# Two-layer transformer trunk with pooling, attention and gated linear attention branches

A Trainium2 kernel in Tile, and a series of changes to it. Each change is traced through the code, then its result is given.

The kernel keeps 256 tokens of width 1024 in two `h` tiles and runs `DEPTH` = 2 layers, each with a normalised mixing stage of three gated branches, an output projection, a feed-forward stage and a per-layer embedding stage. Most weights arrive by DMA into `raw` tiles, are split into `hi` and `lo` halves by ScalarE and VectorE, and feed TensorE groups that accumulate in `ps` tiles of one PSUM bank each. The branches are generators such as `att_gen` and `gla_gen`; each is started once its projections exist and is run to its end by `finish` before its results are used. `gla_gen` cuts the tokens into four chunks of 64, builds masked in-chunk products and three running states, and adds the state product to each later chunk. The framework derives the waits between engines from the tiles that each instruction reads and writes, and hands out slots per tag, with 47 for tag `w` and 8 for `ps`.

## The inputs

The reference program's inputs, by name, type and shape:

~~~text
x: float32 [1, 256, 1024]
p: float32 [2, 1, 256, 256]
positions: int32 [1, 256]
norm_mix: float32 [2, 1024]
w_in: float32 [2, 1024, 6440]
pool_w: float32 [2, 4, 128, 128]
pool_scale: float32 [2, 512]
cmp_pos_k: float32 [2, 32, 64]
cmp_w_k: float32 [2, 2048, 64]
cmp_pos_v: float32 [2, 32, 64]
cmp_w_v: float32 [2, 2048, 64]
gla_w_gate: float32 [2, 16, 256]
gla_b_gate: float32 [2, 256]
gla_norm: float32 [2, 128]
w_branch: float32 [2, 3, 512, 1024]
w_out: float32 [2, 1024, 1024]
norm_ffn: float32 [2, 1024]
w_ff1: float32 [2, 1024, 4096]
w_ff2: float32 [2, 4096, 1024]
norm_ple: float32 [2, 1024]
w_ple_gate: float32 [2, 1024, 1024]
w_ple_proj: float32 [2, 256, 1024]
norm_final: float32 [1024]
~~~

## The kernel

This version passes the check below. Parts that the changes do not touch are left out, as marked.

~~~python
import numpy as np
import concourse.bass as bass
import concourse.tile as tile
from concourse import mybir
F32 = mybir.dt.float32
F32R = mybir.dt.float32r
I32 = mybir.dt.int32
U32 = mybir.dt.uint32
AF = mybir.ActivationFunctionType
ALU = mybir.AluOpType
AX = mybir.AxisListType
PSUM = bass.MemoryType.PSUM
D = 1024
DEPTH = 2
EPS = 1e-6
NEG = -3.0e38
TAU_INV = 1.0 / 16.0
MAGIC = float(0x5F3759DF + 0x40000000 - 0x400000)
TWO_PI = 6.283185307179586
POOL_WINDOWS = (2, 4, 8, 16)
C_U, C_Q, C_KV, C_QK, C_V, C_AR, C_GM = 0, 512, 1024, 1816, 2328, 2840, 3368
K_ID, K_CAUS, K_GLA, K_CMP, K_SEL, K_INV, K_N = 0, 128, 256, 384, 416, 418, 426
RAW_BUFS = 3
HL_BUFS = 8
W_BUFS = 47
PREP_AHEAD = 5
LOAD_AHEAD = 4
LAST = 256
SEQ = "baqkvGuHIghi"
def _two_pi_parts():
    parts, rest = [], TWO_PI
    for lsb in (6, 15, 24):
        q = np.floor(rest * 2.0 ** lsb) / 2.0 ** lsb
        parts.append(float(q))
        rest -= q
    parts.append(float(np.float32(rest)))
    return parts
def shape_constants():
    c = np.zeros((128, K_N), np.float32)
    r = np.arange(128)
    c[:, K_ID:K_ID + 128] = np.eye(128)
    c[:, K_CAUS:K_CAUS + 128] = np.where(r[None, :] <= r[:, None], 0.0, NEG)
    c[:, K_GLA:K_GLA + 128] = (r[:, None] <= r[None, :]) & (r[:, None] // 64 == r[None, :] // 64)
    n = np.arange(16)
    for t in range(2):
        ok = (n[None, :] < 15) & (16 * n[None, :] + 31 <= t * 128 + r[:, None])
        c[:, K_CMP + 16 * t:K_CMP + 16 * (t + 1)] = np.where(ok, 0.0, NEG)
    c[r, K_SEL + (r // 16) % 2] = 1.0
    c[:, K_INV:K_INV + 8] = np.power(np.float32(500000.0), -np.arange(8, dtype=np.float32) * np.float32(0.125))
    s = np.arange(256)
    m = np.zeros((4, 256, 256), np.float32)
    for k, w in enumerate(POOL_WINDOWS):
        cnt = np.minimum(s + 1, w).astype(np.float32)
        band = (s[:, None] <= s[None, :]) & (s[:, None] > s[None, :] - w)
        m[k] = band.astype(np.float32) / cnt[None, :] - np.eye(256, dtype=np.float32)
    pm = np.zeros((128, 3, 4, 128), np.float32)
    for k in range(4):
        pm[:, 0, k] = m[k][:128, :128]
        pm[:, 1, k] = m[k][:128, 128:]
        pm[:, 2, k] = m[k][128:, 128:]
    return c, np.ascontiguousarray(pm)
class Unit:
    def __init__(self, src, slots=4, cols=512):
        self.src, self.slots, self.cols = src, slots, cols
        self.raw = None
        self.half = {}
class Group:
    quiet = False
    def __init__(self, unit, pairs, acc, first, last, post=None, cols=None):
        self.unit, self.pairs, self.acc, self.cols = unit, pairs, acc, cols or slice(0, unit.cols)
        self.first, self.last, self.post = first, last, post
class Columns:
    def __init__(self, unit, c, rhs, acc, first, last, post=None):
        self.unit, self.c, self.rhs, self.acc, self.first, self.last, self.post = unit, c, rhs, acc, first, last, post
class Hook:
    def __init__(self, fn):
        self.fn = fn
class Box:
    pass
def trunk(tc, x, p, positions, norm_mix, w_in, pool_w, pool_scale, cmp_pos_k, cmp_w_k, cmp_pos_v,
          cmp_w_v, gla_w_gate, gla_b_gate, gla_norm, w_branch, w_out, norm_ffn, w_ff1, w_ff2,
          norm_ple, w_ple_gate, w_ple_proj, norm_final, cst, pmat, out):
    nc = tc.nc
    mm = nc.tensor.matmul
    act = nc.scalar.activation
    tt = nc.vector.tensor_tensor
    ts = nc.vector.tensor_scalar
    stt = nc.vector.scalar_tensor_tensor
    from contextlib import ExitStack
    es = ExitStack()
    with es:
        cp = es.enter_context(tc.tile_pool(name="cp", bufs=1))
        wp = es.enter_context(tc.tile_pool(name="wp", bufs=W_BUFS))
        rp = es.enter_context(tc.tile_pool(name="rp", bufs=RAW_BUFS))
        hp = es.enter_context(tc.tile_pool(name="hp", bufs=HL_BUFS))
        gp = es.enter_context(tc.tile_pool(name="gp", bufs=1))
        sp = es.enter_context(tc.tile_pool(name="sp", bufs=2))
        pp = es.enter_context(tc.tile_pool(name="pp", bufs=8, space=PSUM))
        es.enter_context(tc.manual_schedule())
        serial = [0]
        def nm(s):
            serial[0] += 1
            return f"{s}{serial[0]}"
        def wt(dt=F32):
            return wp.tile([128, 512], dt, tag="w", name=nm("w"))
        def ps():
            return pp.tile([128, 512], F32, tag="ps", name=nm("ps"))
        def small(n, tag, bufs=2, dt=F32):
            return sp.tile([128, n], dt, tag=tag, name=nm(tag), bufs=bufs)
        load = nc.sync.dma_start
        h = [cp.tile([128, D], F32, name=f"h{t}") for t in range(2)]
        con = cp.tile([128, K_N], F32, name="con")
# ... lines 113 to 115 left out
        rst = cp.tile([128, 512], F32, name="rst")
        cols = cp.tile([128, 108], F32, name="cols")
        mixg = cp.tile([128, 16], F32, name="mixg")
        rope = cp.tile([128, 2, 2, 8], F32, name="rope")
        kbd = cp.tile([128, 32], F32, name="kbd")
        kbs = cp.tile([128, 64], F32R, name="kbs")
        final_gain = gp.tile([128, D], F32, name="final_gain")
        def gain(key, k):
            kind, i = key
            c = 8 * i + k
            return mixg[:, c:c + 1] if kind == "mix" else cols[:, {"ffn": 76, "ple": 92}[kind] + c:][:, 0:1]
        def prefetch(u):
            u.raw = rp.tile([128, u.slots, u.cols], F32, tag="raw", name=nm("raw"))
            if isinstance(u.src, list):
                for part, src in u.src:
                    load(u.raw[part], src)
            else:
                load(u.raw, u.src)
        def high(u, i):
            a, b = 2 * i, min(2 * i + 2, u.slots)
            hi = hp.tile([128, b - a, u.cols], F32R, tag="hi", name=nm("hi"))
            lo = hp.tile([128, b - a, u.cols], F32R, tag="lo", name=nm("lo"))
            act(hi, u.raw[:, a:b, :], AF.Copy)
            u.half[i] = (hi, lo)
        def low(u, i):
            a, b = 2 * i, min(2 * i + 2, u.slots)
            hi, lo = u.half[i]
            tt(lo, u.raw[:, a:b, :], hi.bitcast(F32), op=ALU.subtract)
        def newton(y, nh, tmp, engine=None, wide=False):
            ts(y.bitcast(I32), nh.bitcast(I32), 1, None, op0=ALU.logical_shift_right)
            ts(y.bitcast(I32), y.bitcast(I32), -1, MAGIC, op0=ALU.mult, op1=ALU.add)
            for _ in range(3):
# ... lines 148 to 152 left out
                if wide:
                    tt(tmp, y, y, op=ALU.mult)
                    tt(tmp, tmp, nh, op=ALU.mult)
                else:
                    stt(tmp, y, nh, y, op0=ALU.mult, op1=ALU.mult)
                stt(y, tmp, 1.5, y, op0=ALU.add, op1=ALU.mult)
        def square_half(s, t, c):
            junk = wt()
            act(junk, h[t][:, c * 512:(c + 1) * 512], AF.Square, scale=1.0 / 32, accum_out=s[:, c:c + 1])
            if c == 0:
                ts(s[:, 2:3], s[:, 0:1], EPS, None, op0=ALU.add)
        def rstd(s):
            ts(s[:, 3:4], s[:, 1:2], s[:, 2:3], -0.5, op0=ALU.add, op1=ALU.mult)
            newton(s[:, 4:5], s[:, 3:4], s[:, 5:6])
        def split_t(src, scale=1.0):
            q = ps()
            for k in range(4):
                nc.tensor.transpose(q[:, k * 128:(k + 1) * 128], src[:, k * 128:(k + 1) * 128], ident)
            return split(q, scale)
        def split(q, scale=1.0):
            hi, lo = wt(F32R), wt(F32R)
            act(hi, q, AF.Copy, scale=scale)
            if scale == 1.0:
                tt(lo, q, hi.bitcast(F32), op=ALU.subtract)
            else:
                stt(lo, q, scale, hi.bitcast(F32), op0=ALU.mult, op1=ALU.subtract)
            return hi, lo
        aT = {}
        rms, half_rms = {}, {}
        def turned(t, c):
            q = ps()
            for k in range(4):
                nc.tensor.transpose(q[:, k * 128:(k + 1) * 128], h[t][:, c * 512 + k * 128:c * 512 + (k + 1) * 128], ident)
            return q
        def gained(q, key, c, out):
            for part in range(2):
                for k in range(4):
                    src, g = q[:, k * 128:(k + 1) * 128], gain(key, 4 * c + k)
                    if part == 0:
                        act(out(0, k), src, AF.Copy, scale=g)
                    else:
                        stt(out(1, k), src, g, out(0, k).bitcast(F32), op0=ALU.mult, op1=ALU.subtract)
        def norm_t(t, key, cs=(0, 1), early=()):
            for c in cs:
                parts = wt(F32R), wt(F32R)
                aT.setdefault((key, t), []).append(parts)
                gained(early[0] if early else turned(t, c), key, c, lambda part, k: parts[part][:, k * 128:(k + 1) * 128])
        def norm_x(t, key, X):
            for c in range(2):
                gained(turned(t, c), key, c,
                       lambda part, k: X[4 * c + k][:, (2 * part + t) * 128:(2 * part + t + 1) * 128])
        def norm_s(t, key):
            s = small(8, "st", 6)
            for c in range(2):
                square_half(s, t, c)
            rstd(s)
            if key[0] == "ffn":
                tt(s[:, 6:7], s[:, 4:5], s[:, 4:5], op=ALU.mult)
            else:
                ts(s[:, 6:7], s[:, 4:5], 0.5, None, op0=ALU.mult)
            rms[key, t] = s[:, 4:5]
            half_rms[key, t] = s[:, 6:7]
        def lhs_of(parts, k):
            hi, lo = parts[k // 4]
            s = slice((k % 4) * 128, (k % 4) * 128 + 128)
            return hi[:, s], lo[:, s]
        sides = []
        def start(name, gen):
            sides.append([name, gen, 0])
# ... lines 222 to 233 left out
        def finish(name):
            for s in list(sides):
                if s[0] == name:
                    for _ in s[1]:
                        pass
                    sides.remove(s)
        items = []
        units = []
        def unit(src, slots=4, cols_=512):
            return Unit(src, slots, cols_)
        def col_unit(w, r0, c0, n):
            return unit(w[r0:r0 + 512, c0:c0 + n].rearrange("(k p) n -> p k n", p=128), 4, n)
        def rows_of(key):
            return lambda t, k: lhs_of(aT[key, t], k)
# ... lines 248 to 269 left out
            def nearest(dst, src):
                ts(dst, src, 1.0 / TWO_PI, big, op0=ALU.mult, op1=ALU.add)
                ts(dst, dst, big, None, op0=ALU.subtract)
            def less(k, part):
                stt(r, k, -part, r, op0=ALU.mult, op1=ALU.add)
# ... lines 275 to 296 left out
        def rotate(xv, t):
            tmp = wt().rearrange("p (a n c j) -> p a n c j", a=4, n=8, c=2)
            xr = xv[:, :, 0:16].rearrange("p n (c j) -> p n c j", c=2)
            for a in range(2):
                tt(tmp[:, a], xr, rope[:, t, a][:, None, None, :].to_broadcast([128, 8, 2, 8]), op=ALU.mult)
            tt(xr[:, :, 0], tmp[:, 0, :, 0], tmp[:, 1, :, 1], op=ALU.subtract)
            tt(xr[:, :, 1], tmp[:, 0, :, 1], tmp[:, 1, :, 0], op=ALU.add)
        def pool_gen(L, i):
# ... lines 305 to 325 left out
            for t in range(2):
                q = ps()
                for g in range(4):
                    o = (g % 2) * 256 + t * 128
                    mm(q[:, g * 128:(g + 1) * 128], pw[:, g * 128:(g + 1) * 128], pooled[g // 2][:, o:o + 128],
                       start=True, stop=True)
                s = wt()
                sc = cols[:, i * 4:(i + 1) * 4][:, :, None].to_broadcast([128, 4, 128])
                tt(s.rearrange("p (g n) -> p g n", g=4), q.rearrange("p (g n) -> p g n", g=4), sc, op=ALU.mult)
                L.yA.append([split(s)])
                yield 4
        def att_gen(L, i):
# ... lines 338 to 343 left out
            for t in range(2):
                nc.gpsimd.memset(pbd[t], 0.0)
            kz = [(wt(F32R), wt(F32R)) for _ in range(2)]
            for g in range(2):
                for part in kz[g]:
                    nc.gpsimd.memset(part[(1 - g) * 64:(2 - g) * 64].bitcast(F32), 0.0)
            yield 2
            xs = [wt() for _ in range(2)]
            xv = [xt.rearrange("p (l v g n) -> p l v g n", l=8, v=2, g=2) for xt in xs]
            for a in range(2):
                nc.gpsimd.memset(xv[a][:, :, :, :, 15:16], 0.0)
            for kv in range(2):
                src = (L.k, L.v)[kv]
# ... lines 357 to 363 left out
                for r in range(2):
                    P = slice(64 * r, 64 * r + 64)
                    for a in range(2):
                        pos = cols[P, c + 8 * a:c + 8 * a + 8][:, None, None, :].to_broadcast([64, 2, 15, 8])
                        tt(xv[a][P, :, kv, :, 0:15].rearrange("p l g n -> p g n l"), qv[P, :, a:a + 15, :, r], pos,
                           op=ALU.add)
                yield 1
# ... lines 371 to 382 left out
            for g in range(2):
                G = slice(g * 64, g * 64 + 64)
                act(kz[g][0][G], q[G], AF.Copy)
                tt(kz[g][1][G], q[G], kz[g][0][G].bitcast(F32), op=ALU.subtract)
            yield 1
            q = ps()
            for l in range(16):
                mm(q[:, 0:64], wkv[l // 4][:, l % 4, :], xs[l // 8][:, (l % 8) * 64:(l % 8 + 1) * 64],
                   start=(l == 0), stop=(l == 15))
            nc.vector.tensor_copy(kbd[0:64, 0:16], q[0:64, 0:16])
            kk = small(16, "kk", 1)
            nc.vector.tensor_copy(kk[0:64], q[0:64, 16:32])
            vT = small(128, "vT", 1)
            nc.vector.tensor_copy(vT[64:128].rearrange("p (i e) -> p i e", i=4),
                                  q[64:128, 32:64][:, None, :].to_broadcast([64, 4, 32]))
            yield 1
            q = ps()
            nc.tensor.transpose(q[:, 0:64], vT[64:128, :], ident[64:128, 64:128])
            q2 = ps()
            mm(q2[64:128, 0:16], ident[0:64, 0:64], kk[0:64], start=True, stop=True)
            nc.vector.tensor_copy(kbd[64:128, 16:32], q2[64:128, 0:16])
            for part in range(2):
                dst = kbs[:, part * 32:(part + 1) * 32]
                if part == 0:
                    nc.vector.tensor_copy(dst, kbd)
                else:
                    tt(dst, kbd, kbs[:, 0:32].bitcast(F32), op=ALU.subtract)
            vbd = small(128, "vbd", 1)
            tt(vbd.rearrange("p (n d) -> p n d", n=2), q[:, 0:64][:, None, :].to_broadcast([128, 2, 64]),
               con[:, K_SEL:K_SEL + 2][:, :, None].to_broadcast([128, 2, 64]), op=ALU.mult)
            yield 2
            sums = [small(16, "sums", 2) for _ in range(2)]
            def weigh(ev, sm, th):
                ts(sm, sm, 1e-30, None, op0=ALU.max)
                nc.vector.reciprocal(sm, sm)
                stt(sm, th, 1.0, sm, op0=ALU.add, op1=ALU.mult)
                tt(ev, ev, sm[..., None].to_broadcast(list(ev.shape)), op=ALU.mult)
            ce = []
            for t in range(2):
                q = ps()
                for a in range(4):
                    A, o = slice(a * 128, (a + 1) * 128), q[:, a * 32:(a + 1) * 32]
                    mm(o, qT[t][0][:, A], kbs[:, 0:32], start=True, stop=False)
                    mm(o, qT[t][0][:, A], kbs[:, 32:64], start=False, stop=False)
                    mm(o, qT[t][1][:, A], kbs[:, 0:32], start=False, stop=True)
                e = small(128, "ce", 2)
                ev = e.rearrange("p (n c) -> p n c", n=8)
                tt(ev, q[:, 0:128].rearrange("p (n c) -> p n c", n=8),
                   con[:, K_CMP + 16 * t:K_CMP + 16 * (t + 1)][:, None, :].to_broadcast([128, 8, 16]), op=ALU.add)
                mx = small(8, "cmx", 2)
                nc.vector.tensor_reduce(mx, ev, axis=AX.X, op=ALU.max)
                ts(mx, mx, 0.5 * NEG, None, op0=ALU.max)
                tt(ev, ev, mx[:, :, None].to_broadcast([128, 8, 16]), op=ALU.subtract)
                act(e, e, AF.Exp)
                sm = small(8, "csm", 2)
                nc.vector.tensor_reduce(sm, ev, axis=AX.X, op=ALU.add)
                weigh(e.rearrange("p (i g c) -> p i g c", i=4, g=2), sm.rearrange("p (i g) -> p i g", i=4),
                      L.gate[t].rearrange("p (g i j) -> p i g j", g=2, j=3)[:, :, :, 0])
# ... lines 441 to 447 left out
            for t in range(2):
                for a in range(4):
                    nc.vector.tensor_copy(pbd[t][32 * a:32 * a + 32, a * 128:(a + 1) * 128],
                                          q[32 * a:32 * a + 32, t * 128:(t + 1) * 128])
                yield 1
# ... lines 453 to 455 left out
            def scores(n):
                t, g, hs = work[n]
                nk = 128 * (t + 1)
                q = ps()
                for a, hd in enumerate(hs):
                    o = q[:, a * 256:(a + 1) * 256].rearrange("p (b k) -> p b k", b=2) if t == 0 else q
                    A = slice(hd * 128, (hd + 1) * 128)
                    kh, kl = (k.rearrange("p (b k) -> p b k", b=2)[:, :, 0:128] if t == 0 else k for k in kz[g])
                    mm(o, qT[t][0][:, A], kh, start=True, stop=False)
                    mm(o, qT[t][0][:, A], kl, start=False, stop=False)
                    mm(o, qT[t][1][:, A], kh, start=False, stop=True)
                na = 512 // nk
                qv = q.rearrange("p (a k) -> p a k", a=na)
                dv = qv[:, :, nk - 128:nk]
                tt(dv, dv, causal[:, None, :].to_broadcast([128, na, 128]), op=ALU.add)
                mx = small(4, "mx", 4)
                nc.vector.tensor_reduce(mx[:, 0:na], qv, axis=AX.X, op=ALU.max, negate=True)
                e = wt()
                c = (g * 4 + hs[0]) * 2
                for a in range(na):
                    act(e[:, a * nk:(a + 1) * nk], q[:, a * nk:(a + 1) * nk], AF.Exp, bias=mx[:, a:a + 1],
                        accum_out=sums[t][:, c + a:c + a + 1])
                th = L.gate[t].rearrange("p (n j) -> p n j", j=3)[:, g * 4 + hs[0]:g * 4 + hs[-1] + 1, 1:3]
                weigh(e.rearrange("p (n b k) -> p n b k", n=len(hs), b=2),
                      sums[t][:, c:c + na].rearrange("p (n b) -> p n b", b=2), th)
                st[n] = e
            def turn(n):
                e = st[n]
                q = ps()
                for a in range(4):
                    nc.tensor.transpose(q[:, a * 128:(a + 1) * 128], e[:, a * 128:(a + 1) * 128], ident)
                s = wt()
                if n % 2:
                    act(s, q, AF.Copy)
                else:
                    nc.vector.tensor_copy(s, q)
                st[n] = s
            L.yB = []
            def mix(n):
                t, _, hs = work[n]
                if n in (0, 4):
                    oT.append(ps())
                    mm(oT[t], vbd, pbd[t], start=True, stop=False)
                o = oT[t][:, hs[0] * 128:(hs[-1] + 1) * 128]
                end = n + 2 == len(work) or work[n + 2][0] != t
                for br in range(2):
                    for b in range(t + 1):
                        for g in range(2):
                            G = slice(g * 64, (g + 1) * 64)
                            s = st[n + g].rearrange("p (n b k) -> p n b k", b=2, k=128)
                            rhs = s[:, :, br] if t == 0 else s[:, br, b]
                            mm(o[G].rearrange("p (n k) -> p n k", k=128) if t == 0 else o[G],
                               L.v[b][:, 256 + br * 128 + g * 64:256 + br * 128 + (g + 1) * 64], rhs,
                               start=False, stop=end and br == 1 and b == t)
                st[n] = st[n + 1] = None
                if end:
                    L.yB.append([split(oT[t], 0.5)])
            la, lb = 2, 4
            for n in range(len(work) + lb + 1):
                if n > lb and (n - lb) % 2:
                    mix(n - lb - 1)
                if la <= n < len(work) + la:
                    turn(n - la)
                if n < len(work):
                    scores(n)
                yield 3
        def gla_gen(L, i):
            wg, al = small(256, "wg", 1), small(256, "al", 1)
            nc.gpsimd.memset(wg, 0.0)
            nc.gpsimd.memset(al, 0.0)
            load(wg[0:16], gla_w_gate[i])
            gn = small(128, "gn", 1)
            load(gn, gla_norm[i].partition_broadcast(128))
            AT = []
            for t in range(2):
                a = wt()
                nc.gpsimd.memset(a, 0.0)
                AT.append(a)
            q = ps()
            for t in range(2):
                nc.tensor.transpose(q[0:16, t * 128:(t + 1) * 128], L.a[t], ident)
            nc.vector.tensor_copy(al[0:16], q[0:16, 0:256])
            yield 2
            q = ps()
            for b in range(2):
                mm(q[:, b * 256:(b + 1) * 256], wg[:, b * 128:(b + 1) * 128], al, start=True, stop=True)
            z = wt()
            for b in range(2):
                ts(z[:, b * 256:(b + 1) * 256], q[:, b * 256:(b + 1) * 256], cols[:, 8 + 2 * i + b:9 + 2 * i + b], None,
                   op0=ALU.add)
            e = wt()
            act(e, z, AF.Abs)
            act(e, e, AF.Exp, scale=-1.0)
            act(e, e, AF.Ln, bias=1.0)
            stt(z, z, 0.0, e, op0=ALU.min, op1=ALU.subtract)
            cs = wt()
            nc.vector.tensor_tensor_scan(cs, rst, z, 0.0, op0=ALU.mult, op1=ALU.add)
            yield 6
            csv = cs.rearrange("p (c n) -> p c n", n=64)
            dd = wt()
            tt(dd.rearrange("p (c n) -> p c n", n=64), csv[:, :, 63:64].to_broadcast([128, 8, 64]), csv, op=ALU.subtract)
            e1, e2 = wt(), wt()
            act(e1, cs, AF.Exp, scale=TAU_INV)
            act(e2, cs, AF.Exp, scale=-TAU_INV)
            act(dd, dd, AF.Exp, scale=TAU_INV)
            bl = small(8, "bl", 1)
            act(bl, csv[:, :, 63], AF.Exp, scale=TAU_INV)
            yield 6
            qs, kt = wt(), wt()
            k_s = [wt() for _ in range(2)]
            for par in range(2):
                nc.gpsimd.memset(k_s[par][(1 - par) * 64:(2 - par) * 64], 0.0)
            for half in range(2):
                q = ps()
                for b in range(2):
                    for t in range(2):
                        c = half * 256 + b * 128
                        nc.tensor.transpose(q[:, b * 256 + t * 128:b * 256 + (t + 1) * 128], L.qk[t][:, c:c + 128], ident)
                if half == 0:
                    stt(qs, q, 0.125, e1, op0=ALU.mult, op1=ALU.mult)
                else:
                    for par in range(2):
                        B = slice(par * 64, par * 64 + 64)
                        tt(k_s[par][B], q[B], e2[B], op=ALU.mult)
                    tt(kt, q, dd, op=ALU.mult)
                yield 2
            yield 4
            q = ps()
            for t in range(2):
                for b in range(2):
                    nc.tensor.transpose(q[:, t * 256 + b * 128:t * 256 + (b + 1) * 128],
                                        kt[:, b * 256 + t * 128:b * 256 + (t + 1) * 128], ident)
            ktt = wt()
            nc.vector.tensor_copy(ktt, q)
            yield 5
            for par in range(2):
                q = ps()
                for t in range(2):
                    for b in range(2):
                        c = b * 256 + t * 128
                        o = (t * 2 + b) * 128
                        mm(q[:, o:o + 128], k_s[par][:, c:c + 128], qs[:, c:c + 128], start=True, stop=True)
                nc.vector.copy_predicated(AT[par].rearrange("p (n k) -> p n k", n=4),
                                          glam[:, None, :].to_broadcast([128, 4, 128]),
                                          q.rearrange("p (n k) -> p n k", n=4))
                yield 6
            state = [wt() for _ in range(3)]
            for c in range(3):
                nc.gpsimd.memset(state[c], 0.0)
            q = [ps(), ps()]
            for c in range(3):
                t, R = c // 2, slice((c % 2) * 64, (c % 2) * 64 + 64)
                for hd in range(4):
                    o = c // 2 * 256 + hd // 2 * 128
                    mm(q[c % 2][(hd % 2) * 64:(hd % 2) * 64 + 64, o:o + 128],
                       ktt[R, t * 256 + hd * 64:t * 256 + (hd + 1) * 64], L.vg[t][R, hd * 128:(hd + 1) * 128],
                       start=True, stop=True)
            for c in range(3):
                for hd in range(4):
                    b = hd // 2
                    B = slice((hd % 2) * 64, (hd % 2) * 64 + 64)
                    V = slice(hd * 128, (hd + 1) * 128)
                    u = q[c % 2][B, c // 2 * 256 + b * 128:c // 2 * 256 + b * 128 + 128]
                    if c == 0:
                        nc.vector.tensor_copy(state[0][B, V], u)
                    else:
                        stt(state[c][B, V], state[c - 1][B, V], bl[B, b * 4 + c:b * 4 + c + 1], u,
                            op0=ALU.mult, op1=ALU.add)
                yield 1
            yield 2
            gss = small(32, "gss", 1)
            os_ = []
            for t in range(2):
                q = ps()
                for hd in range(4):
                    V = slice(hd * 128, (hd + 1) * 128)
                    b = hd // 2
                    A = AT[hd % 2][:, (t * 2 + b) * 128:(t * 2 + b + 1) * 128]
                    for c in range(2):
                        mm(q[c * 64:c * 64 + 64, V], A[:, c * 64:c * 64 + 64], L.vg[t][:, V], start=True, stop=(2 * t + c == 0))
                    for c in range(2):
                        if 2 * t + c > 0:
                            mm(q[c * 64:c * 64 + 64, V], qs[:, b * 256 + t * 128 + c * 64:b * 256 + t * 128 + c * 64 + 64],
                               state[2 * t + c - 1][:, V], start=False, stop=True)
                sq = wt()
                act(sq, q, AF.Square)
                nc.vector.tensor_reduce(gss[:, t * 4:(t + 1) * 4], sq.rearrange("p (n d) -> p n d", n=4), axis=AX.X, op=ALU.add)
                os_.append(q)
                yield 2
            g0, g1, g2, g3 = (gss[:, a * 8:(a + 1) * 8] for a in range(4))
            ts(g0, g0, 1.0 / 128, EPS, op0=ALU.mult, op1=ALU.add)
            ts(g1, g0, -0.5, None, op0=ALU.mult)
            newton(g2, g1, g3, wide=True)
            ys = []
            for t in range(2):
                wv_ = L.rw[t].rearrange("p (n d) -> p n d", n=4)
                stt(wv_, wv_, rms[("mix", i), t], gn[:, None, :].to_broadcast([128, 4, 128]), op0=ALU.mult, op1=ALU.mult)
                y = wt()
                for hd in range(4):
                    V = slice(hd * 128, (hd + 1) * 128)
                    stt(y[:, V], os_[t][:, V], g2[:, t * 4 + hd:t * 4 + hd + 1], L.rw[t][:, V], op0=ALU.mult, op1=ALU.mult)
                ys.append(y)
                yield 1
            L.yC = []
            for t in range(2):
                L.yC.append([split_t(ys[t], 0.5)])
                yield 3
        def emb_gen(L, i):
            s = wt()
            load(s.rearrange("q (t c) -> q t c", t=2), p[i, 0].rearrange("(t q) c -> q t c", q=128))
            yield 5
            q = ps()
            for t in range(2):
                for k in range(2):
                    c = slice(t * 256 + k * 128, t * 256 + (k + 1) * 128)
                    nc.tensor.transpose(q[:, c], s[:, c], ident)
            L.pT = split(q)
        def layer(i):
            L = Box()
            L.u, L.q, L.k, L.v, L.gate = [None] * 2, [None] * 2, [None] * 2, [None] * 2, [None] * 2
            L.a, L.rw, L.qk, L.vg = [None] * 2, [None] * 2, [None] * 2, [None] * 2
            L.T = {}
            L.f = {}
            kmix, kffn, kple = ("mix", i), ("ffn", i), ("ple", i)
            def hook(fn, *a):
                items.append(Hook(lambda: fn(*a)))
            def two(w, c0, n=512):
                return [col_unit(w, 0, c0, n), col_unit(w, 512, c0, n)]
            def post_q(t, q):
                s = wt()
                act(s.rearrange("p (i g d) -> p g i d", i=4, g=2), q.rearrange("p (g i d) -> p g i d", i=4, g=2), AF.Copy,
                    scale=rms[kmix, t])
                L.q[t] = s
            def post_kv1(t, q):
                L.k[t], L.v[t] = wt(), wt()
                for dst, c, e in ((L.k[t], 0, act), (L.v[t], 128, None)):
                    o4 = dst[:, 0:256].rearrange("p (g u d) -> p g u d", g=2, u=2)
                    i4 = q[:, c:c + 128].rearrange("p (g d) -> p g d", g=2)[:, :, None, :].to_broadcast([128, 2, 2, 64])
                    if e is act:
                        act(o4, i4, AF.Copy, scale=rms[kmix, t])
                        act(dst[:, 256:384], q[:, c + 256:c + 384], AF.Copy, scale=rms[kmix, t])
                    else:
                        ts(o4, i4, rms[kmix, t], None, op0=ALU.mult)
                        ts(dst[:, 256:384], q[:, c + 256:c + 384], rms[kmix, t], None, op0=ALU.mult)
            def post_kv2(t, q):
                act(L.k[t][:, 384:512], q[:, 0:128], AF.Copy, scale=rms[kmix, t])
                ts(L.v[t][:, 384:512], q[:, 128:256], rms[kmix, t], None, op0=ALU.mult)
                finish("rope")
                L.gate[t] = small(24, "gate", 2)
                act(L.gate[t], q[:, 256:280], AF.Tanh, scale=half_rms[kmix, t])
                rotate(L.q[t].rearrange("p (n d) -> p n d", n=8), t)
                rotate(L.k[t].rearrange("p (n d) -> p n d", n=8), t)
                if t == 1:
                    start("att", att_gen(L, i))
            def post_u(t, q):
                L.u[t] = wt()
                act(L.u[t], q, AF.Copy, scale=rms[kmix, t])
                if t == 1:
                    start("pool", pool_gen(L, i))
            got = set()
            def ready(c, t):
                got.add((c, t))
                if len(got) == 8:
                    start("gla", gla_gen(L, i))
            def post_ar1(t, q):
                L.a[t] = small(16, "a", 2)
                ts(L.a[t], q[:, 0:16], rms[kmix, t], None, op0=ALU.mult)
                L.rw[t] = L.rw[t] or wt()
                act(L.rw[t][:, 0:248], q[:, 16:264], AF.Tanh, scale=half_rms[kmix, t])
                stt(L.rw[t][:, 0:248], L.rw[t][:, 0:248], 1.0, q[:, 16:264], op0=ALU.add, op1=ALU.mult)
                ready("a", t)
            def post_ar2(t, q):
                L.rw[t] = L.rw[t] or wt()
                act(L.rw[t][:, 248:512], q[:, 0:264], AF.Tanh, scale=half_rms[kmix, t])
                stt(L.rw[t][:, 248:512], L.rw[t][:, 248:512], 1.0, q[:, 0:264], op0=ALU.add, op1=ALU.mult)
                ready("b", t)
            def post_qk(t, q):
                L.qk[t] = wt()
                ts(L.qk[t], q, rms[kmix, t], None, op0=ALU.mult)
                ready("q", t)
            def post_v(t, q):
                L.vg[t] = wt()
                act(L.vg[t], q, AF.Copy, scale=rms[kmix, t])
                ready("v", t)
            def post_gm(br, n):
                def f(t, q):
                    L.T[br, t, n] = wt()
                    act(L.T[br, t, n], q, AF.Tanh, scale=half_rms[kmix, t])
                return f
# ... lines 745 to 747 left out
            if i == 0:
# ... lines 749 to 751 left out
                first = cq[0][0]
                items.append(Group(first.unit, first.pairs[:3], first.acc, True, False))
                items[-1].quiet = True
                hook(norm_t, 1, kmix, (0,))
                hook(norm_t, 0, kmix, (1,), early)
                items.append(Group(first.unit, first.pairs[3:], first.acc, False, False))
                items.append(cq[1][0])
                hook(lambda: need(units[1], 1))
# ... lines 760 to 766 left out
                cq[1] = []
            else:
                items.append(cq[0][0])
                hook(norm_s, 0, kmix)
# ... lines 771 to 781 left out
            def feed(c):
                c0, n, post = feeds[c]
                for gs in chunk(kmix, two(wi, c0, n), post, n):
                    items.extend(gs)
            def gm(br, ns=(0, 1)):
                for n in ns:
                    for gs in chunk(kmix, two(wi, C_GM + br * D + n * 512), post_gm(br, n)):
                        items.extend(gs)
            def branch(br, name, attr, first, ns=(0, 1)):
                for n in ns:
                    if br == 1:
                        wr = w_branch[i, br][:, n * 512:(n + 1) * 512].rearrange("(g i d) n -> g d i n", g=2, i=4)
                        u = unit([(slice(g * 64, g * 64 + 64), wr[g]) for g in range(2)])
                    else:
                        u = col_unit(w_branch[i, br], 0, n * 512, 512)
                    for t in range(2):
                        box = Box()
                        def post(t=t, n=n, box=box):
                            T = L.T[br, t, n]
                            stt(T, T, 1.0, box.ps, op0=ALU.add, op1=ALU.mult)
                            if first:
                                L.T["m", t, n] = T
                            else:
                                m = L.T["m", t, n]
                                tt(m, m, T, op=ALU.add)
                        pairs = [(s, (lambda t=t, s=s: lhs_of(getattr(L, attr)[t], s))) for s in range(4)]
                        items.append(Group(u, pairs, (box, 512), True, True, post))
            for c in SEQ:
                if c in feeds:
# ... lines 811 to 813 left out
                elif c == "g":
                    hook(finish, "pool")
                    branch(0, "pool", "yA", True)
                elif c == "h":
                    hook(finish, "att")
                    branch(1, "att", "yB", False)
                elif c == "i":
                    hook(finish, "gla")
                    branch(2, "gla", "yC", False)
            hook(finish, "emb")
            L.mT = {}
            def merge_t(n, t):
                L.mT[t, n] = split_t(L.T["m", t, n], 0.5)
            wu = {(kh, n): col_unit(w_out[i], kh * 512, n * 512, 512) for kh in range(2) for n in range(2)}
            wbox = {(t, n): Box() for t in range(2) for n in range(2)}
            def out_group(kh, t, n):
                pairs = [(s, (lambda s=s: (L.mT[t, kh][0][:, s * 128:(s + 1) * 128],
                                           L.mT[t, kh][1][:, s * 128:(s + 1) * 128]))) for s in range(4)]
                def post():
                    hv = h[t][:, n * 512:(n + 1) * 512]
                    tt(hv, wbox[t, n].ps, hv, op=ALU.add)
                items.append(Group(wu[kh, n], pairs, (wbox[t, n], 512), kh == 0, kh == 1, post if kh == 1 else None))
            tail = items.pop()
# ... lines 837 to 851 left out
            X = []
# ... lines 853 to 861 left out
                    def post(t=t, n=n, box=box):
                        L.pw[t, n] = wt()
                        act(L.pw[t, n], box.ps, AF.Copy, scale=0.5)
# ... lines 865 to 888 left out
            def ff2_group(j, t, n, u):
                def lhs(s):
                    o = s % 2 * 256 + t * 128
                    hi, lo = L.f[j, s // 2]
                    return hi[:, o:o + 128], lo[:, o:o + 128]
                def post():
                    hv = h[t][:, n * 512:(n + 1) * 512]
                    stt(hv, ybox[t, n].ps, half_rms[kffn, t], hv, op0=ALU.mult, op1=ALU.add)
                items.append(Group(u, [(s, (lambda s=s: lhs(s))) for s in range(4)], (ybox[t, n], 512), j == 0, j == 7,
                                   post if j == 7 else None))
# ... lines 899 to 913 left out
            def post_g(n):
                def f(t, q):
                    s = wt()
                    act(s, q, AF.Tanh, scale=half_rms[kple, t])
                    stt(s, s, 1.0, L.pw[t, n], op0=ALU.add, op1=ALU.mult)
                    hv = h[t][:, n * 512:(n + 1) * 512]
                    tt(hv, hv, s, op=ALU.add)
                return f
# ... lines 922 to 1008 left out
        def raw_free():
            if loaded < RAW_BUFS:
                return True
            u = units[loaded - RAW_BUFS]
            return n_lo > where[id(u), u.slots // 2 - 1]
        def fetch(n):
            nonlocal loaded
            while loaded < min(len(units), n + LOAD_AHEAD + 1) and raw_free():
                prefetch(units[loaded])
                loaded += 1
        def next_low():
            nonlocal n_lo
            if n_lo < n_hi:
                low(*halves[n_lo])
                n_lo += 1
        def next_high(n):
            nonlocal n_hi, live
            if n_hi < len(halves) and live < HL_BUFS:
                u = halves[n_hi][0]
                if place[id(u)] < loaded and place[id(u)] <= n + PREP_AHEAD:
                    high(*halves[n_hi])
                    n_hi += 1
                    live += 1
        def step(n):
            next_low()
            next_high(n)
            fetch(n)
        def need(u, i):
            while n_lo <= where[id(u), i]:
                fetch(place[id(u)])
                next_high(place[id(u)])
                next_low()
# ... lines 1041 to 1043 left out
        u0.raw = rp.tile([128, 4, 512], F32, tag="raw", name=nm("raw"))
        u1 = units[1]
        u1.raw = rp.tile([128, 4, 512], F32, tag="raw", name=nm("raw"))
        def rows_in(t, c):
            load(h[t][:, c * 512:(c + 1) * 512], x[0, t * 128:(t + 1) * 128, c * 512:(c + 1) * 512])
        def half_in(u, c):
            load(u.raw[:, 2 * c:2 * c + 2, :], u.src[:, 2 * c:2 * c + 2, :])
# ... lines 1051 to 1079 left out
        def late_start():
            q = ps()
            nc.tensor.transpose(q[:, 0:108], rows[0:108, 0:128], ident[0:108, 0:108])
            nc.vector.tensor_copy(cols, q[:, 0:108])
            start("rope", rope_setup())
# ... lines 1085 to 1127 left out
_INS = ["x", "p", "positions", "norm_mix", "w_in", "pool_w", "pool_scale", "cmp_pos_k", "cmp_w_k", "cmp_pos_v",
        "cmp_w_v", "gla_w_gate", "gla_b_gate", "gla_norm", "w_branch", "w_out", "norm_ffn", "w_ff1", "w_ff2",
        "norm_ple", "w_ple_gate", "w_ple_proj", "norm_final"]
def kernel(**inputs):
# ... lines 1132 to 1137 left out
    args = [nc.dram_tensor(n, a.shape, mybir.dt.from_np(a.dtype), kind="ExternalInput").ap() for n, a in arrays.items()]
    res = nc.dram_tensor("out_h", (1, 256, D), F32, kind="ExternalOutput").ap()
# ... lines 1140 to 1144 left out
~~~

## The check

Each version is built for the chip and then run in the instruction-level simulator with its race detector on. The run must end, and the outputs must be finite and agree with the reference within bounds. A version can fail by a data race (a PSUM bank conflict among them), a semaphore race, a deadlock, NaN or inf, wrong values, a read of memory that it has not written, or a refusal by the build. The simulator fills memory that was never written with NaN and refuses most reads of bytes that still belong to an earlier tile. Tile gives a tile its slot at its first write; tiles of one tag take their slots in the order in which the code first writes them, while other ready work may be reordered; a deadlock over slots is found when the kernel is built.

## Change 1, to the kernel above

~~~diff
--- before.py
+++ after.py
@@ -606,8 +606,8 @@
             for c in range(3):
                 t, R = c // 2, slice((c % 2) * 64, (c % 2) * 64 + 64)
                 for hd in range(4):
-                    o = c // 2 * 256 + hd // 2 * 128
-                    mm(q[c % 2][(hd % 2) * 64:(hd % 2) * 64 + 64, o:o + 128],
+                    o = c % 2 * 256 + hd // 2 * 128
+                    mm(q[c // 2][(hd % 2) * 64:(hd % 2) * 64 + 64, o:o + 128],
                        ktt[R, t * 256 + hd * 64:t * 256 + (hd + 1) * 64], L.vg[t][R, hd * 128:(hd + 1) * 128],
                        start=True, stop=True)
             for c in range(3):
~~~

The change makes the state matmuls write chunk `c` to `q[c // 2]` at column offset `c % 2 * 256`, and leaves the expression for `u` alone. Two things are to be checked: whether matmuls on the lower and upper rows of `ktt` never write one PSUM bank at the same time, and whether `u` reads for each `c` the columns which that chunk's matmuls wrote.

A tile from `ps()` has 512 float32 columns, which is one 2 KiB bank. With `o = c % 2 * 256 + hd // 2 * 128` and `q[c // 2]`, chunk 0 fills columns 0 to 255 of `q[0]` and chunk 1 fills columns 256 to 511 of that same bank. Chunk 0's stationary operand is on rows 0 to 63 of `ktt`, chunk 1's on rows 64 to 127: two row tiles. `c` = 0, `hd` = 2 writes partitions 0 to 63 at columns 128 to 255; two matmuls later `c` = 1, `hd` = 0 writes those partitions at columns 256 to 383.

The loop body holds only `mm` calls, issued back to back. In the Trainium skill, the TensorE page lets matmuls of different row tiles overlap, and the PSUM page leaves it to software to keep them off one bank and quadrant. Disjoint columns do not separate them, so this is a data race.

The columns are wrong as well: `u` for `c` = 1 reads chunk 2's product in `q[1]`, and for `c` = 2 chunk 1's in `q[0]`. Those reads come after the colliding writes.

Verdict: it fails with a data race.

Result: the version failed with a data race.

~~~text
PsumBankConflict: PSUM bank conflict (core 0): PE WRITE(ps350_1719) and the earlier PE WRITE(ps350_1719) both use PSUM bank 2, partitions 0-31, and nothing orders them: the earlier instruction is PE instruction #790 and engine PE is only synchronized with PE instructions through #732. PSUM collision: two Tensor Engine matmuls from different row tiles (stationary operands at SBUF partitions 0 and 64, tiling mode 64x64) write the same PSUM bank quadrant (partitions 0-63 and 0-63) without ordering. The PE array runs different row tiles of one tiling mode concurrently; on trn2 this is NRT error 1004 (PSUM_COLLISION) at 4 or more fp32 columns per matmul and silently wrong sums at 1-2 columns. Order the two with a semaphore wait, or put them on different banks. (neuron-cc's scheduler fences such pairs, in a pass concourse does not run; Tile serializes the accesses to each PSUM bank.)
[cut]
~~~

## Change 2, to the kernel above

~~~diff
--- before.py
+++ after.py
@@ -520,9 +520,7 @@
                     scores(n)
                 yield 3
         def gla_gen(L, i):
-            wg, al = small(256, "wg", 1), small(256, "al", 1)
-            nc.gpsimd.memset(wg, 0.0)
-            nc.gpsimd.memset(al, 0.0)
+            wg = small(256, "wg", 1)
             load(wg[0:16], gla_w_gate[i])
             gn = small(128, "gn", 1)
             load(gn, gla_norm[i].partition_broadcast(128))
@@ -534,11 +532,12 @@
             q = ps()
             for t in range(2):
                 nc.tensor.transpose(q[0:16, t * 128:(t + 1) * 128], L.a[t], ident)
+            al = small(256, "al", 1)
             nc.vector.tensor_copy(al[0:16], q[0:16, 0:256])
             yield 2
             q = ps()
             for b in range(2):
-                mm(q[:, b * 256:(b + 1) * 256], wg[:, b * 128:(b + 1) * 128], al, start=True, stop=True)
+                mm(q[:, b * 256:(b + 1) * 256], wg[0:16, b * 128:(b + 1) * 128], al[0:16], start=True, stop=True)
             z = wt()
             for b in range(2):
                 ts(z[:, b * 256:(b + 1) * 256], q[:, b * 256:(b + 1) * 256], cols[:, 8 + 2 * i + b:9 + 2 * i + b], None,
@@ -561,10 +560,7 @@
             bl = small(8, "bl", 1)
             act(bl, csv[:, :, 63], AF.Exp, scale=TAU_INV)
             yield 6
-            qs, kt = wt(), wt()
-            k_s = [wt() for _ in range(2)]
-            for par in range(2):
-                nc.gpsimd.memset(k_s[par][(1 - par) * 64:(2 - par) * 64], 0.0)
+            qs, k_s, kt = wt(), wt(), wt()
             for half in range(2):
                 q = ps()
                 for b in range(2):
@@ -574,9 +570,7 @@
                 if half == 0:
                     stt(qs, q, 0.125, e1, op0=ALU.mult, op1=ALU.mult)
                 else:
-                    for par in range(2):
-                        B = slice(par * 64, par * 64 + 64)
-                        tt(k_s[par][B], q[B], e2[B], op=ALU.mult)
+                    tt(k_s, q, e2, op=ALU.mult)
                     tt(kt, q, dd, op=ALU.mult)
                 yield 2
             yield 4
@@ -589,12 +583,13 @@
             nc.vector.tensor_copy(ktt, q)
             yield 5
             for par in range(2):
+                B = slice(par * 64, par * 64 + 64)
                 q = ps()
                 for t in range(2):
                     for b in range(2):
                         c = b * 256 + t * 128
                         o = (t * 2 + b) * 128
-                        mm(q[:, o:o + 128], k_s[par][:, c:c + 128], qs[:, c:c + 128], start=True, stop=True)
+                        mm(q[:, o:o + 128], k_s[B, c:c + 128], qs[B, c:c + 128], start=True, stop=True)
                 nc.vector.copy_predicated(AT[par].rearrange("p (n k) -> p n k", n=4),
                                           glam[:, None, :].to_broadcast([128, 4, 128]),
                                           q.rearrange("p (n k) -> p n k", n=4))
@@ -602,20 +597,19 @@
             state = [wt() for _ in range(3)]
             for c in range(3):
                 nc.gpsimd.memset(state[c], 0.0)
-            q = [ps(), ps()]
             for c in range(3):
                 t, R = c // 2, slice((c % 2) * 64, (c % 2) * 64 + 64)
+                q = ps()
                 for hd in range(4):
-                    o = c // 2 * 256 + hd // 2 * 128
-                    mm(q[c % 2][(hd % 2) * 64:(hd % 2) * 64 + 64, o:o + 128],
+                    b = hd // 2
+                    mm(q[(hd % 2) * 64:(hd % 2) * 64 + 64, b * 128:(b + 1) * 128],
                        ktt[R, t * 256 + hd * 64:t * 256 + (hd + 1) * 64], L.vg[t][R, hd * 128:(hd + 1) * 128],
                        start=True, stop=True)
-            for c in range(3):
                 for hd in range(4):
                     b = hd // 2
                     B = slice((hd % 2) * 64, (hd % 2) * 64 + 64)
                     V = slice(hd * 128, (hd + 1) * 128)
-                    u = q[c % 2][B, c // 2 * 256 + b * 128:c // 2 * 256 + b * 128 + 128]
+                    u = q[B, b * 128:(b + 1) * 128]
                     if c == 0:
                         nc.vector.tensor_copy(state[0][B, V], u)
                     else:
@@ -631,12 +625,17 @@
                     V = slice(hd * 128, (hd + 1) * 128)
                     b = hd // 2
                     A = AT[hd % 2][:, (t * 2 + b) * 128:(t * 2 + b + 1) * 128]
-                    for c in range(2):
-                        mm(q[c * 64:c * 64 + 64, V], A[:, c * 64:c * 64 + 64], L.vg[t][:, V], start=True, stop=(2 * t + c == 0))
-                    for c in range(2):
-                        if 2 * t + c > 0:
-                            mm(q[c * 64:c * 64 + 64, V], qs[:, b * 256 + t * 128 + c * 64:b * 256 + t * 128 + c * 64 + 64],
-                               state[2 * t + c - 1][:, V], start=False, stop=True)
+                    def inter(c):
+                        mm(q[(c % 2) * 64:(c % 2) * 64 + 64, V], qs[:, b * 256 + c * 64:b * 256 + (c + 1) * 64],
+                           state[c - 1][:, V], start=False, stop=True)
+                    if t == 0:
+                        mm(q[0:64, V], A[:, 0:64], L.vg[0][:, V], start=True, stop=True)
+                        mm(q[64:128, V], A[:, 64:128], L.vg[0][:, V], start=True, stop=False)
+                        inter(1)
+                    else:
+                        mm(q[:, V], A, L.vg[1][:, V], start=True, stop=False)
+                        inter(2)
+                        inter(3)
                 sq = wt()
                 act(sq, q, AF.Square)
                 nc.vector.tensor_reduce(gss[:, t * 4:(t + 1) * 4], sq.rearrange("p (n d) -> p n d", n=4), axis=AX.X, op=ALU.add)
~~~

The change makes the `gla_gen` matmuls read partition slices of `wg`, `al`, `k_s` and `qs` instead of whole tiles, gives each state chunk its own `q`, and moves the inter-chunk products into `inter`. Two things are to be checked: whether every sliced matmul reads only written rows and contracts all the rows it needs, and whether each `inter` call adds to the partial sum that its `start=True` matmul left.

`load(wg[0:16], gla_w_gate[i])` and `nc.vector.tensor_copy(al[0:16], q[0:16, 0:256])` write rows 0 to 15, exactly the 16 gate inputs that the gate matmul contracts. The `stt` into `qs` and `tt(k_s, q, e2, op=ALU.mult)` fill all 128 rows; slice `B` takes the 64 key rows of one head. The two values of `par` use different row tiles, but each has its own `ps()` bank. Each state chunk likewise has one `q` and one row range `R`, and `u` reads `q[B, b * 128:(b + 1) * 128]`, where that head was written.

For `t` = 0, `inter(1)` adds to rows 64 to 127, just begun with `stop=False`. For `t` = 1, one matmul begins all 128 rows; `inter(2)` adds to rows 0 to 63 and `inter(3)` to rows 64 to 127. By the Trainium skill's PSUM page, `start=True` clears written-bits and leaves data, and the next head's start follows this head's last sum.

Tag `w` loses one `k_s` tile, and in code order the state loop holds one bank at a time instead of two.

Verdict: it passes the check.

Result: the version passed the check.

## Change 3, on top of change 2

~~~diff
--- before.py
+++ after.py
@@ -537,7 +537,7 @@
             yield 2
             q = ps()
             for b in range(2):
-                mm(q[:, b * 256:(b + 1) * 256], wg[0:16, b * 128:(b + 1) * 128], al[0:16], start=True, stop=True)
+                mm(q[:, b * 256:(b + 1) * 256], wg[:, b * 128:(b + 1) * 128], al, start=True, stop=True)
             z = wt()
             for b in range(2):
                 ts(z[:, b * 256:(b + 1) * 256], q[:, b * 256:(b + 1) * 256], cols[:, 8 + 2 * i + b:9 + 2 * i + b], None,
~~~

The change makes the gate matmul take all 128 partitions of `wg` and `al` as operands, in place of partitions 0 to 15. Two things are to be checked: whether all 128 partitions of `wg` and `al` have been written before the matmul reads them, and whether partitions 16 to 127 contribute exactly zero to `q`.

`wg = small(256, "wg", 1)` is a tile of 128 partitions, and the only write to it in `gla_gen` is `load(wg[0:16], gla_w_gate[i])`. `al` has the same height, and its only write is `nc.vector.tensor_copy(al[0:16], q[0:16, 0:256])`. Both names are local to the generator. The new matmul reads `wg[:, b * 128:(b + 1) * 128]` and `al`: 128 rows each, of which 16 are written and 112 are not. In layer 0 these are the first tiles of their tags, so the `b` = 0 matmul already reads unwritten memory. `wg` is the stationary operand, which is loaded before `al` streams past it, so its read comes first; `al` carries the same fault in the same instruction.

The product sums `wg[k, m] * al[k, n]` over every row `k`. For rows 16 to 127 neither factor was set to zero. The simulator has NaN there, and a chip would add whatever those bytes hold, so `q`, then `z` and the decay computed from it, would be spoiled there too.

Verdict: it reads memory that it has not written, or goes out of bounds.

Result: the version read memory that it had not written, or went out of bounds.

~~~text
RuntimeError: Attempt to read data for sbuf tensor wg187_966 (id: 172) accessed memory that's partially uninitialized
~~~
